# A change to a kernel

A Trainium2 kernel in Tile. Each change is traced through the code before it is run; then its result is given, and at the end why.

## The inputs

From the reference program:

~~~python
D_MODEL = 1024
BATCH = 1
SEQ = 512
DEPTH = 1
CHUNK = 64
LEFT_CHUNKS = 8
HEAD_DIM = 64
N_HEADS_A = 8
N_HEADS_B = 8
WIDTH_A = N_HEADS_A * HEAD_DIM
WIDTH_B = N_HEADS_B * HEAD_DIM
MAX_REL = 128
N_REL = 2 * MAX_REL + 1
QUERY_BLOCK = 128
D_FF = 2816
CONV_WIDTH = 3
IN_WIDTH = 3 * WIDTH_A + 3 * WIDTH_B + 2 * D_MODEL
EPS = 1e-6
kernel_name = "hybrid_chunked_stickbreaking_convglu_block"
_drawn_inputs = setup_inputs
def setup_inputs(seed: int = 0) -> dict:
    key = jax.random.key(seed)
    ks = jax.random.split(key, 16)
    f32 = jnp.float32
    nrm = lambda k, shape, scale: jax.random.normal(k, shape, f32) * scale
    return {
        "x": nrm(ks[0], (BATCH, SEQ, D_MODEL), 1.0),
        "norm1_g": 1.0 + nrm(ks[1], (DEPTH, D_MODEL), 0.02),
        "w_in": nrm(ks[2], (DEPTH, D_MODEL, IN_WIDTH), D_MODEL ** -0.5),
        "q_norm_g": 1.0 + nrm(ks[3], (DEPTH, HEAD_DIM), 0.02),
        "k_norm_g": 1.0 + nrm(ks[4], (DEPTH, HEAD_DIM), 0.02),
        "rel_bias": nrm(ks[5], (DEPTH, N_HEADS_A, N_REL), 0.2),
        "w_branch_a": nrm(ks[6], (DEPTH, WIDTH_A, D_MODEL), WIDTH_A ** -0.5),
        "w_branch_b": nrm(ks[7], (DEPTH, WIDTH_B, D_MODEL), WIDTH_B ** -0.5),
        "w_out": nrm(ks[8], (DEPTH, D_MODEL, D_MODEL), D_MODEL ** -0.5),
        "norm2_g": 1.0 + nrm(ks[9], (DEPTH, D_MODEL), 0.02),
        "w_ffn_up": nrm(ks[10], (DEPTH, D_MODEL, 2 * D_FF), D_MODEL ** -0.5),
        "ffn_conv_w": nrm(ks[11], (DEPTH, CONV_WIDTH, 2 * D_FF), CONV_WIDTH ** -0.5),
        "ffn_conv_b": nrm(ks[12], (DEPTH, 2 * D_FF), 0.01),
        "w_ffn_down": nrm(ks[13], (DEPTH, D_FF, D_MODEL), D_FF ** -0.5),
    }
def setup_inputs(seed=0):
    import zlib
    import numpy as np
    out = dict(_drawn_inputs(seed))
    spreads = {}
    factors = {'norm1_g': 5.496,
     'q_norm_g': 8.0,
     'k_norm_g': 8.0,
     'rel_bias': 4.946,
     'norm2_g': 3.915,
     'ffn_conv_b': 8.0}
    for name, (base, spread) in spreads.items():
        noise = np.random.default_rng([zlib.crc32(name.encode()), seed]).standard_normal(out[name].shape)
        drawn = base * np.exp(spread * noise) if base else spread * noise
        out[name] = __import__('jax').numpy.asarray(drawn.astype(out[name].dtype))
    for name, factor in factors.items():
        out[name] = (out[name] * factor).astype(out[name].dtype)
    return out
~~~

## The kernel

This version passes the check below.

~~~python
from contextlib import ExitStack
import concourse.bass as bass
import concourse.tile as tile
from concourse import mybir
from concourse.masks import make_identity
from concourse._compat import with_exitstack
F32 = mybir.dt.float32
F32R = mybir.dt.float32r
AF = mybir.ActivationFunctionType
ALU = mybir.AluOpType
AX = mybir.AxisListType
PSUM = bass.MemoryType.PSUM
P = 128
S = 512
D = 1024
NT = S // P
NK = D // P
DFF = 2816
NF = DFF // P
DH = 64
EPS = 1e-6
NEG = -3.0e38
R_G1 = 0
R_G2 = 8
R_QG = 16
R_KG = 17
R_CW = 18
R_CB = R_CW + 3 * 2 * NF
N_ROWS = R_CB + 2 * NF
HALF_ROWS = N_ROWS // 2
@with_exitstack
def block_kernel(ctx: ExitStack, tc: tile.TileContext, x, params, rbx, w_in,
                 w_ba, w_bb, w_out, w_up, w_down, out):
    nc = tc.nc
    V, A, G, PE, SP = nc.vector, nc.scalar, nc.gpsimd, nc.tensor, nc.sync
    wp = ctx.enter_context(tc.tile_pool(name="wp", bufs=2))
    cp = ctx.enter_context(tc.tile_pool(name="cp", bufs=1))
    A.preload_act_table_set("exp_and_others")
    WARM = 3
    ident = cp.tile([P, P], F32, tag="ident", name="ident")
    make_identity(nc, ident)
    par = cp.tile([P, N_ROWS], F32, tag="par", name="par")
    nhalf = cp.tile([P, 8], F32, tag="nhalf", name="nhalf")
    G.memset(nhalf, -0.5)
    qg8 = cp.tile([P, 1], F32, tag="qg8", name="qg8")
    reset = cp.tile([P, S], F32, tag="reset", name="reset")
    G.memset(reset, 0.0)
    G.affine_select(reset, reset, pattern=[[-1, S]], compare_op=ALU.is_gt, fill=1.0,
                    base=S - P - 1, channel_multiplier=1)
    def rstd_of(ss, n, width, name):
        r = cp.tile([P, 8], F32, tag="rs", name=name, bufs=4)
        V.tensor_scalar(r[:, :n], ss, 1.0 / width, EPS, op0=ALU.mult, op1=ALU.add)
        G.tensor_tensor(r[:, :n], r[:, :n], nhalf[:, :n], op=ALU.pow)
        return r
    w0 = w_in[0]
    def win_cols(c0):
        return [(slice(0, 256), w0[:, c0:c0 + 256].rearrange("(k p) c -> p k c", p=P))]
    def win_pair(p):
        return [(slice(0, 128), w0[:, 1536 + P * p:1664 + P * p].rearrange("(k p) c -> p k c", p=P)),
                (slice(128, 256), w0[:, 2048 + P * p:2176 + P * p].rearrange("(k p) c -> p k c", p=P))]
    def wup_pair(j):
        wu = w_up[0]
        return [(slice(0, 128), wu[:, P * j:P * j + P].rearrange("(k p) c -> p k c", p=P)),
                (slice(128, 256), wu[:, DFF + P * j:DFF + P * j + P].rearrange("(k p) c -> p k c", p=P))]
    def branch_half(w, i):
        return [(slice(0, 512), w[0][:, 512 * i:512 * i + 512].rearrange("(k p) c -> p k c", p=P))]
    def rows_pair(w, i):
        return [(slice(0, 1024), w[0][256 * i:256 * i + 256, :].rearrange("(k p) c -> p k c", p=P))]
    chunks = {}
    order = []
    def add(key, kn, views):
        chunks[key] = (kn, views)
        order.append(key)
    fill_order = ["qA0", "kA0", "vA0", "qA1", "kA1", "vA1", "gA0", "vB0", "gA1", "qkB0", "gA2", "qkB1",
                  "gA3", "vB1", "yA0", "qkB2", "yA1", "qkB3"]
    cols = {"qA": 0, "kA": 512, "vA": 1024, "vB": 2560, "gA": 3072}
    for key in fill_order:
        i = int(key[-1])
        if key.startswith("qkB"):
            add(key, 8, win_pair(i))
        elif key.startswith("yA"):
            add(key, 4, branch_half(w_ba, i))
        else:
            add(key, 8, win_cols(cols[key[:2]] + 256 * i))
    for i in range(4):
        add(f"gB{i}", 8, win_cols(4096 + 256 * i))
    for i in range(2):
        add(f"yB{i}", 4, branch_half(w_bb, i))
    for i in range(4):
        add(f"wo{i}", 2, rows_pair(w_out, i))
    for j in range(NF):
        add(f"up{j}", 8, wup_pair(j))
    for j in range(NF // 2):
        add(f"dn{j}", 2, rows_pair(w_down, j))
    raws, splits = {}, {}
    def load(i):
        if i < len(order):
            for _ in load_parts(i, 1):
                pass
    def load_parts(i, parts):
        key = order[i]
        kn, views = chunks[key]
        raw = wp.tile([P, 2048], F32, tag="raw", name=f"raw_{key}")
        r3 = raw.rearrange("p (k c) -> p k c", k=kn)
        n = kn // parts
        for j in range(parts):
            for sl, ap in views:
                SP.dma_start(r3[:, j * n:(j + 1) * n, sl], ap[:, j * n:(j + 1) * n, :])
            raws[i] = raw
            yield
    def split_gen(i, pieces):
        if i >= len(order):
            return
        key = order[i]
        kn, _ = chunks[key]
        raw = raws.pop(i)
        hi = wp.tile([P, 2048], F32R, tag="whi", name=f"whi_{key}")
        lo = wp.tile([P, 2048], F32R, tag="wlo", name=f"wlo_{key}")
        splits[key] = (hi.rearrange("p (k c) -> p k c", k=kn), lo.rearrange("p (k c) -> p k c", k=kn))
        w = 2048 // pieces
        for j in range(pieces):
            sl = slice(j * w, (j + 1) * w)
            A.copy(hi[:, sl], raw[:, sl])
            E = G if i < 3 and (i > 0 or j % 2) else V
            E.tensor_tensor(lo[:, sl], raw[:, sl], hi[:, sl].bitcast(F32), op=ALU.subtract)
            if j == pieces - 1:
                load(i + 2)
            yield
    pos = {k: i for i, k in enumerate(order)}
    def run_chunk(key, body, pieces=4):
        sp = split_gen(pos[key] + 1, pieces)
        hi, lo = splits.pop(key)
        for _ in body(hi, lo):
            next(sp, None)
            yield
        for _ in sp:
            pass
    def mm3(ps, sh, sl, mh, ml, first, last):
        PE.matmul(ps, sh, mh, start=first, stop=False)
        PE.matmul(ps, sh, ml, start=False, stop=False)
        PE.matmul(ps, sl, mh, start=False, stop=last)
    hth = cp.tile([P, NK, S], F32R, tag="hth", name="hth")
    htl = cp.tile([P, NK, S], F32R, tag="htl", name="htl")
    xs = cp.tile([P, NT, D], F32, tag="xs", name="xs")
    gb = cp.tile([P, D], F32, tag="gb", name="gb")
    ap_ctx = ExitStack()
    def apool(name):
        return ap_ctx.enter_context(tc.tile_pool(name=name, bufs=1))
    pool_v, pool_st, pool_qn, pool_pt, pool_wk, pool_o = [
        apool(n) for n in ("pv", "pst", "pqn", "ppt", "pwk", "po")]
    ps_ctx = ExitStack()
    pp = ps_ctx.enter_context(tc.tile_pool(name="pp", bufs=1, space=PSUM))
    def ptile(tag, bufs, name):
        return pp.tile([P, S], F32, tag=tag, name=name, bufs=bufs)
    NSC = 2
    SC = lambda n: ptile("sc", NSC, n)
    TR = lambda n: ptile("tr", 2, n)
    PV = lambda n: ptile("pv", 1, n)
    MM = lambda n: ptile("mm", 5 - NSC, n)
    def load_x(t):
        SP.dma_start(xs[:, t, :], x[0, t * P:(t + 1) * P, :])
    grow = pool_pt.tile([1, D], F32, tag="ptl", name="grow", bufs=2)
    prow = pool_o.tile([HALF_ROWS, 2, P], F32, tag="of", name="prow")
    SP.dma_start(grow, params[R_G1:R_G1 + 8, :].rearrange("r c -> (r c)").unsqueeze(0))
    load_x(0)
    first = load_parts(0, 2)
    next(first)
    load_x(1)
    next(first)
    for t in range(2, NT):
        load_x(t)
    load(1)
    for i in range(2):
        SP.dma_start(prow[:, i, :], params[i * HALF_ROWS:(i + 1) * HALF_ROWS, :])
    warm = pool_pt.tile([P, 1280], F32R, tag="pth", name="warm", bufs=2)
    V.memset(warm[:, 0:512].bitcast(F32), 0.0)
    pw = MM("warm")
    for i in range(WARM):
        PE.matmul(pw, warm[:, 0:P], warm[:, 0:512], start=True, stop=True)
    ones = pool_o.tile([1, P], F32, tag="oh", name="ones", bufs=4)
    V.memset(ones, 1.0)
    g1 = []
    for i in range(2):
        ps = SC(f"g1b{i}")
        PE.matmul(ps, ones, grow[:, i * 512:(i + 1) * 512], start=True, stop=True)
        g1.append(ps)
    def norm_T(src, xn, gain, t, psum, nm):
        ss = cp.tile([P, 1], F32, tag="ss", name=f"ss_{nm}{t}", bufs=4)
        dump = pool_st.tile([P, D], F32, tag="skh", name=f"dump_{nm}{t}", bufs=2)
        A.activation(dump, src, AF.Square, accum_out=ss)
        rs = rstd_of(ss, 1, D, f"rs_{nm}{t}")
        for b in range(2):
            cs = slice(b * 512, (b + 1) * 512)
            V.scalar_tensor_tensor(xn[:, cs], src[:, cs], rs[:, 0:1], gain[b], op0=ALU.mult, op1=ALU.mult)
            ps = psum(f"tp_{nm}{t}{b}")
            for k in range(4):
                PE.transpose(ps[:, k * P:(k + 1) * P], xn[:, (4 * b + k) * P:(4 * b + k + 1) * P], ident)
            p3 = ps.rearrange("p (k q) -> p k q", k=4)
            hv = hth[:, 4 * b:4 * b + 4, t * P:(t + 1) * P]
            A.copy(hv, p3)
            V.tensor_tensor(htl[:, 4 * b:4 * b + 4, t * P:(t + 1) * P], p3, hv.bitcast(F32), op=ALU.subtract)
    sp0 = split_gen(0, 4)
    for t in range(NT):
        xn = pool_qn.tile([P, D], F32, tag=("qn", "kn")[t % 2], name=f"xn1{t}")
        norm_T(xs[:, t, :], xn, g1, t, TR, "n1")
        if t == 0:
            for _ in sp0:
                pass
    kg = par[:, R_KG:R_KG + 1]
    for i in range(2):
        ps = TR(f"parT{i}")
        PE.transpose(ps[:, :HALF_ROWS], prow[:, i, :], ident[:HALF_ROWS, :HALF_ROWS])
        A.copy(par[:, i * HALF_ROWS:(i + 1) * HALF_ROWS], ps[:, :HALF_ROWS])
    V.tensor_scalar_mul(qg8, par[:, R_QG:R_QG + 1], 0.125)
    vts, qns, kns, stk = {}, {}, {}, {}
    def tok_groups(hi, lo, name, evac):
        for tp in range(2):
            ps = MM(f"{name}_{tp}")
            for j in range(2):
                t = 2 * tp + j
                o = ps[:, j * 256:(j + 1) * 256]
                for k in range(NK):
                    ts_ = slice(t * P, (t + 1) * P)
                    mm3(o, hth[:, k, ts_], htl[:, k, ts_], hi[:, k, :], lo[:, k, :], k == 0, k == NK - 1)
                if j == 1:
                    evac(tp, ps)
                yield
    def v_body(key):
        def body(hi, lo):
            vt = pool_v.tile([P, NT, 4, P], F32R, tag="v", name=f"v_{key}", bufs=2)
            vts[key] = vt
            def evac(tp, ps):
                p4 = ps.rearrange("p (t h d) -> p t h d", t=2, h=4)
                dst = vt[:, 2 * tp:2 * tp + 2]
                A.copy(dst[:, :, :, 0:DH], p4)
                V.tensor_tensor(dst[:, :, :, DH:P], p4, dst[:, :, :, 0:DH].bitcast(F32), op=ALU.subtract)
            yield from tok_groups(hi, lo, key, evac)
        return body
    def qk_body(key, store):
        def body(hi, lo):
            qn = pool_qn.tile([P, NT, 256], F32, tag="qn" if key[0] == "q" else "kn", name=f"n_{key}")
            store[key] = qn
            def evac(tp, ps):
                sq = pool_wk.tile([P, S], F32, tag="wa", name=f"sq_{key}{tp}", bufs=4)
                A.activation(sq, ps, AF.Square)
                ss = cp.tile([P, 8], F32, tag="ss8", name=f"ss_{key}{tp}", bufs=2)
                V.reduce_sum(ss, sq.rearrange("p (h d) -> p h d", d=DH), axis=AX.X)
                rs = rstd_of(ss, 8, DH, f"rs_{key}{tp}")
                V.tensor_tensor(qn[:, 2 * tp:2 * tp + 2, :].rearrange("p t (h d) -> p (t h) d", d=DH),
                                ps.rearrange("p (h d) -> p h d", d=DH),
                                rs.unsqueeze(2).to_broadcast([P, 8, DH]), op=ALU.mult)
            yield from tok_groups(hi, lo, key, evac)
        return body
    def stack_tiles(name):
        q = pool_st.tile([P, 2, S], F32R, tag="sq", name=f"sq_{name}", bufs=2)
        kh = pool_st.tile([P, 2, S], F32R, tag="skh", name=f"skh_{name}", bufs=2)
        kl = pool_st.tile([P, S], F32R, tag="skl", name=f"skl_{name}", bufs=2)
        stk[name] = (q, kh, kl)
        return q, kh, kl
    LO, HI = slice(0, 64), slice(64, 128)
    def stack_q(q, ps, scale):
        sc = lambda sl: scale if isinstance(scale, float) else scale[sl]
        for h, (own, oth) in enumerate(((LO, HI), (HI, LO))):
            A.activation(q[own, h, :], ps[own, :], AF.Copy, scale=sc(own))
            V.scalar_tensor_tensor(q[oth, h, :], ps[own, :], sc(own), q[own, h, :].bitcast(F32),
                                   op0=ALU.mult, op1=ALU.subtract)
    def stack_k(kh, kl, ps, scale):
        sc = lambda sl: scale if isinstance(scale, float) else scale[sl]
        for h, (own, oth) in enumerate(((LO, HI), (HI, LO))):
            A.activation(kh[own, h, :], ps[own, :], AF.Copy, scale=sc(own))
            V.scalar_tensor_tensor(kl[own, :], ps[own, :], sc(own), kh[own, h, :].bitcast(F32),
                                   op0=ALU.mult, op1=ALU.subtract)
            A.activation(kh[oth, h, :], ps[own, :], AF.Copy, scale=sc(own))
    def a_stack(half, i):
        name = f"A{2 * half + i}"
        q, kh, kl = stack_tiles(name)
        for src, which in ((qns[f"qA{half}"], 0), (kns[f"kA{half}"], 1)):
            ps = TR(f"qkT_{name}{which}")
            for t in range(NT):
                PE.transpose(ps[:, t * P:(t + 1) * P], src[:, t, i * P:(i + 1) * P], ident)
            if which == 0:
                stack_q(q, ps, qg8)
            else:
                stack_k(kh, kl, ps, kg)
    def feat_groups(hi, lo, name, n, kn, mh, ml, evac):
        for j in range(n):
            ps = MM(f"{name}_{j}")
            for k in range(kn):
                cs = slice(j * P, (j + 1) * P)
                mm3(ps, hi[:, k, cs], lo[:, k, cs], mh(k), ml(k), k == 0, k == kn - 1)
                if kn == 8 and k == 3:
                    yield
            evac(j, ps)
            yield
    hT_h = lambda k: hth[:, k, :]
    hT_l = lambda k: htl[:, k, :]
    def qkb_body(p):
        def body(hi, lo):
            q, kh, kl = stack_tiles(f"B{p}")
            def evac(j, ps):
                if j == 0:
                    stack_q(q, ps, 0.125)
                else:
                    stack_k(kh, kl, ps, 1.0)
            yield from feat_groups(hi, lo, f"qkB{p}", 2, NK, hT_h, hT_l, evac)
        return body
    mix = {}
    ots = {"A": [], "B": []}
    def gA_body(i):
        def body(hi, lo):
            if i == 0:
                mix["t"] = cp.tile([P, NK, S], F32, tag="xs", name="mixA")
            m = mix["t"]
            def evac(j, ps):
                A.copy(m[:, 2 * i + j, :], ps)
            yield from feat_groups(hi, lo, f"gA{i}", 2, NK, hT_h, hT_l, evac)
        return body
    def yA_body(i):
        def body(hi, lo):
            m = mix["t"]
            o = ots["A"]
            if i == 0:
                for f in range(0, NK, 2):
                    behind(A.activation(m[:, f:f + 2, :], m[:, f:f + 2, :], AF.Sigmoid), a_exps)
            def evac(j, ps):
                f = 4 * i + j
                V.tensor_tensor(m[:, f, :], ps, m[:, f, :], op=ALU.mult)
            yield from feat_groups(hi, lo, f"yA{i}", 4, 4, lambda k: o[k][0], lambda k: o[k][1], evac)
        return body
    gbs = {}
    def gB_body(i):
        def body(hi, lo):
            def evac(j, ps):
                if i < 2 and j == 0:
                    gbs["t"] = pool_qn.tile([P, 2, S], F32, tag=("qn", "kn")[i], name=f"gb{i}")
                if i < 2:
                    g = gbs["t"][:, j, :]
                else:
                    tag, bufs = (("tt", 2), ("wa", 4))[i - 2]
                    g = pool_wk.tile([P, S], F32, tag=tag, name=f"gb{i}{j}", bufs=bufs)
                b_sigs.append(A.activation(g, ps, AF.Sigmoid))
                gbs[2 * i + j] = g
            yield from feat_groups(hi, lo, f"gB{i}", 2, NK, hT_h, hT_l, evac)
        return body
    def fill_body(key):
        i = int(key[-1])
        if key.startswith("qkB"):
            return qkb_body(i)
        if key[0] == "v":
            return v_body(key)
        if key[0] in "qk":
            return qk_body(key, qns if key[0] == "q" else kns)
        return {"gA": gA_body, "yA": yA_body, "gB": gB_body}[key[:2]](i)
    fills = [(k, fill_body(k)) for k in order[1:order.index("yB0")]]
    done = set()
    def fill_gen():
        for key, body in fills:
            yield from ((key, None) for _ in run_chunk(key, body))
            done.add(key)
    fg = fill_gen()
    def fill_until(key):
        while key not in done:
            if next(fg, None) is None:
                break
    def head_state(br, h):
        return stk[f"{br}{h // 2}"], h % 2
    tts = {}
    def bias_tile(h):
        tt = pool_wk.tile([P, S], F32, tag="tt", name=f"tt{h}", bufs=2)
        src = bass.AP(rbx.tensor, h * 639, [[1, P], [1, S]])
        SP.dma_start(tt, src)
        G.memset(tt[0:64, 0:64], NEG)
        tts[h] = tt
    def qk(br, h, t):
        (q, kh, kl), i = head_state(br, h)
        n = (t + 1) * P
        own = (LO, HI)[i]
        ps = SC(f"s_{br}{h}{t}")
        ts_ = slice(t * P, (t + 1) * P)
        PE.matmul(ps[:, :n], q[:, i, ts_], kh[:, i, 0:n], start=True, stop=False)
        PE.matmul(ps[:, :n], q[own, i, ts_], kl[own, 0:n], start=False, stop=True)
        return ps
    def soft_a(h, t, ps):
        n = (t + 1) * P
        s = pool_wk.tile([P, S], F32, tag="wa", name=f"sA{h}{t}", bufs=4)
        st = cp.tile([P, 4], F32, tag="st", name=f"st{h}{t}", bufs=4)
        V.tensor_tensor_reduce(out=s[:, :n], in0=ps[:, :n], in1=tts[h][:, n - 1::-1], scale=1.0,
                               scalar=NEG, op0=ALU.add, op1=ALU.max, accum_out=st[:, 0:1])
        V.tensor_scalar_mul(st[:, 1:2], st[:, 0:1], -1.0)
        e = pool_wk.tile([P, S], F32, tag="wb", name=f"eA{h}{t}", bufs=4)
        a_exps.append(A.activation(e[:, :n], s[:, :n], AF.Exp, bias=st[:, 1:2], accum_out=st[:, 2:3]))
        del a_exps[:-4]
        V.reciprocal(st[:, 3:4], st[:, 2:3])
        V.tensor_scalar(e[:, :n], e[:, :n], st[:, 3:4], None, op0=ALU.mult)
        return e
    a_exps, b_sigs = [], []
    def behind(ins, others):
        for o in others:
            tc.add_manual_dep(ins.ins, o.ins.name, mybir.DependencyInfo(
                mybir.DependencyClass.NoSync, mybir.DependencyReason.DATA), reason="table order")
        return ins
    def soft_b(h, t, ps):
        n = (t + 1) * P
        a = pool_wk.tile([P, S], F32, tag="wa", name=f"aB{h}{t}", bufs=4)
        b = pool_wk.tile([P, S], F32, tag="wb", name=f"bB{h}{t}", bufs=4)
        ins = A.activation(a[:, :n], ps[:, :n], AF.Sigmoid, scale=-1.0)
        if h < 2:
            behind(ins, a_exps)
        A.activation(b[:, :n], ps[:, :n], AF.Sigmoid)
        ar = a[:, 1:n][:, ::-1]
        V.tensor_tensor_scan(ar, ar, reset[:, S - n:S - 1][:, ::-1], 1.0, op0=ALU.mult, op1=ALU.max)
        V.tensor_tensor(b[:, :n - 1], b[:, :n - 1], a[:, 1:n], op=ALU.mult)
        G.affine_select(b[:, n - P:n], b[:, n - P:n], pattern=[[-1, P]], compare_op=ALU.is_gt,
                        fill=0.0, base=0, channel_multiplier=1)
        return b
    OFF = {0: 0, 1: 512 - 128, 3: 896 - 384, 2: 1024 - 256}
    pts = {}
    def trans(br, h, t, e):
        if t == 0:
            pts[br, h] = (pool_pt.tile([P, 1280], F32R, tag="pth", name=f"pth_{br}{h}", bufs=2),
                          pool_pt.tile([P, 1280], F32R, tag="ptl", name=f"ptl_{br}{h}", bufs=2))
        ph, pl = pts[br, h]
        ps = TR(f"pT_{br}{h}{t}")
        for k in range(t + 1):
            PE.transpose(ps[:, k * P:(k + 1) * P], e[:, k * P:(k + 1) * P], ident)
        parts = [(0, t + 1)] if t < 3 else [(0, 3), (3, 4)]
        for k0, k1 in parts:
            o = OFF[k0] + t * P
            src = ps[:, k0 * P:k1 * P]
            n = k1 - k0
            def view(tl):
                if n == 1:
                    return tl[:, o:o + P]
                return bass.AP(tl.tensor, tl.offset + o, [list(tl.ap[0]), [384, n], [1, P]])
            if n > 1:
                src = src.rearrange("p (k q) -> p k q", q=P)
            A.copy(view(ph), src)
            V.tensor_tensor(view(pl), src, view(ph).bitcast(F32), op=ALU.subtract)
    def pv(br, h):
        ph, pl = pts.pop((br, h))
        vt = vts[f"v{br}{h // 4}"]
        ps = PV(f"pv_{br}{h}")
        for k in range(NT):
            o, n = OFF[k] + k * P, S - k * P
            for j, src in enumerate((ph, pl)):
                PE.matmul(ps[:, k * P:], vt[:, k, h % 4, :], src[:, o:o + n],
                          start=(k == 0 and j == 0), stop=(k == NT - 1 and j == 1))
        i = h % 2
        if i == 0:
            pv.o = pool_o.tile([P, S], F32, tag="of", name=f"of_{br}{h}", bufs=1)
        tmp = pool_wk.tile([P, S], F32, tag="wb", name=f"ot_{br}{h}", bufs=4)
        own, oth = ((LO, HI), (HI, LO))[i]
        A.copy(tmp[own, :], ps[oth, :])
        V.tensor_tensor(pv.o[own, :], ps[own, :], tmp[own, :], op=ALU.add)
        if i == 1:
            oh = pool_o.tile([P, S], F32R, tag="oh", name=f"oh_{br}{h}", bufs=4)
            ol = pool_o.tile([P, S], F32R, tag="ol", name=f"ol_{br}{h}", bufs=4)
            A.copy(oh, pv.o)
            V.tensor_tensor(ol, pv.o, oh.bitcast(F32), op=ALU.subtract)
            ots[br].append((oh, ol))
    steps = [("A", h, t) for h in range(8) for t in range(NT)] + \
            [("B", h, t) for h in range(8) for t in range(NT)]
    need = {("A", 0): "kA0", ("A", 4): "kA1", ("B", 0): "qkB0", ("B", 2): "qkB1",
            ("B", 4): "qkB2", ("B", 6): "qkB3"}
    need_v = {("A", 0): "vA0", ("A", 4): "vA1", ("B", 0): "vB0", ("B", 4): "vB1"}
    g0 = run_chunk("qA0", qk_body("qA0", qns))
    load(1) if 1 not in raws and "kA0" not in splits else None
    for _ in g0:
        pass
    fill_until("kA0")
    SP.dma_start(gb, params[R_G2:R_G2 + 8, :].rearrange("r c -> (r c)").unsqueeze(0).to_broadcast([P, D]))
    n_groups = 4 * (len(fills) - 1)
    LA = 3
    HP = 100
    emitted = 0
    pend = []
    def start_step(idx):
        br, h, t = steps[idx]
        if t == 0:
            if (br, h) in need:
                fill_until(need[br, h])
            if br == "A":
                if h % 4 == 0:
                    a_stack(h // 4, 0)
                    a_stack(h // 4, 1)
                bias_tile(h)
        with tc.high_priority(HP):
            ps = qk(br, h, t)
            e = soft_a(h, t, ps) if br == "A" else soft_b(h, t, ps)
        pend.append((br, h, t, e))
    for s in range(LA):
        start_step(s)
    for s in range(len(steps)):
        if s + LA < len(steps):
            start_step(s + LA)
        target = n_groups * (s + 1) / (len(steps) + 3)
        while emitted < target:
            next(fg, None)
            emitted += 1
        br, h, t, e = pend.pop(0)
        with tc.high_priority(HP):
            trans(br, h, t, e)
        if t == NT - 1:
            if (br, h) in need_v:
                fill_until(need_v[br, h])
            with tc.high_priority(HP):
                pv(br, h)
    for _ in fg:
        pass
    mxs, mxt = [], {}
    def yB_body(i):
        def body(hi, lo):
            o = ots["B"]
            m = mix["t"]
            def evac(j, ps):
                f = 4 * i + j
                g = gbs[f]
                V.tensor_tensor(g, ps, g, op=ALU.mult)
                V.tensor_tensor(m[:, f, :], g, m[:, f, :], op=ALU.add)
                if f % 4 == 0:
                    mxt["h"] = pool_v.tile([P, 4, S], F32R, tag="v", name=f"mh{f}", bufs=2)
                if f % 2 == 0:
                    mxt["l"] = pool_pt.tile([P, 2, S], F32R, tag=("pth", "ptl")[f // 2 % 2], name=f"ml{f}", bufs=2)
                mh, ml = mxt["h"][:, f % 4, :], mxt["l"][:, f % 2, :]
                A.copy(mh, m[:, f, :])
                V.tensor_tensor(ml, m[:, f, :], mh.bitcast(F32), op=ALU.subtract)
                mxs.append((mh, ml))
            yield from feat_groups(hi, lo, f"yB{i}", 4, 4, lambda k: o[k][0], lambda k: o[k][1], evac)
        return body
    for i in range(2):
        for _ in run_chunk(f"yB{i}", yB_body(i)):
            pass
    ps_ctx.close()
    fps = ctx.enter_context(tc.tile_pool(name="fps", bufs=4, space=PSUM))
    BANK = lambda n, i: fps.tile([P, S], F32, tag=f"b{i % 2}", name=n)
    behind(A.preload_act_table_set("silu_and_others"), b_sigs)
    x2 = cp.tile([P, NT, D], F32, tag="xs", name="x2")
    for t in range(NT):
        SP.dma_start(x2[:, t, :], x[0, t * P:(t + 1) * P, :])
    def rows_group(prefix, banks, src, n, fin, c, t, hi, lo):
        for hf in range(2):
            if c == 0:
                banks[t, hf] = BANK(f"{prefix}_{t}{hf}", t // 2)
            ps = banks[t, hf]
            for kk in range(2):
                sh, sl = src[2 * c + kk]
                ts_, cs = slice(t * P, (t + 1) * P), slice(hf * 512, (hf + 1) * 512)
                mm3(ps, sh[:, ts_], sl[:, ts_], hi[:, kk, cs], lo[:, kk, cs],
                    c == 0 and kk == 0, c == n - 1 and kk == 1)
            if c == n - 1:
                fin(t, hf, ps)
            yield
    def rows_product(prefix, n, src, fin):
        banks = {}
        def body(c):
            def b(hi, lo):
                for t in range(NT):
                    yield from rows_group(prefix, banks, src, n, fin, c, t, hi, lo)
            return b
        for c in range(n):
            for _ in run_chunk(f"{prefix}{c}", body(c)):
                pass
    def fin_out(t, hf, ps):
        cs = slice(hf * 512, (hf + 1) * 512)
        V.tensor_tensor(x2[:, t, cs], ps, x2[:, t, cs], op=ALU.add)
        if hf == 1:
            xn = (pool_qn if t < 2 else pool_st).tile([P, D], F32, tag=("qn", "kn", "sq", "sq")[t],
                                                      name=f"xn2{t}", bufs=1 if t < 2 else 2)
            norm_T(x2[:, t, :], xn, (gb[:, 0:512], gb[:, 512:1024]), t, lambda n: BANK(n, t // 2), "n2")
    banks = {}
    last = {}
    def wo_body(c):
        def body(hi, lo):
            last[c] = (hi, lo)
            for cc, tt in ([(c, range(NT))] if c < 2 else [(c, (0, 1))] if c == 2 else
                           [(3, (0, 1)), (2, (2, 3)), (3, (2, 3))]):
                for t in tt:
                    yield from rows_group("wo", banks, mxs, 4, fin_out, cc, t, *last[cc])
                if cc == 2 and c == 3:
                    yield "split"
        return body
    for c in range(3):
        for _ in run_chunk(f"wo{c}", wo_body(c)):
            pass
    hi, lo = splits.pop("wo3")
    sp = iter(())
    for y in wo_body(3)(hi, lo):
        if y == "split":
            sp = split_gen(pos["up0"], 4)
        next(sp, None)
    for _ in sp:
        pass
    ap_ctx.close()
    fp = ctx.enter_context(tc.tile_pool(name="fp", bufs=1))
    acts = []
    def conv(ps, tile_idx, tag):
        c = fp.tile([P, S], F32, tag=tag, name=f"cv{tile_idx}", bufs=2)
        cw = lambda j: par[:, R_CW + 2 * NF * j + tile_idx:R_CW + 2 * NF * j + tile_idx + 1]
        A.activation(c, ps, AF.Identity, scale=cw(2), bias=par[:, R_CB + tile_idx:R_CB + tile_idx + 1])
        V.scalar_tensor_tensor(c[:, 1:], ps[:, 0:S - 1], cw(1), c[:, 1:], op0=ALU.mult, op1=ALU.add)
        V.scalar_tensor_tensor(c[:, 2:], ps[:, 0:S - 2], cw(0), c[:, 2:], op0=ALU.mult, op1=ALU.add)
        return c
    def up_mm(ps, hi, lo, o, c0, c1):
        for k in range(NK):
            mm3(ps[:, c0:c1], hi[:, k, o:o + P], lo[:, k, o:o + P],
                hth[:, k, c0:c1], htl[:, k, c0:c1], k == 0, k == NK - 1)
            if k == 3:
                yield
        yield
    def up_fin(j, pg, pu, g=None):
        if g is None:
            g = conv(pg, j, "cg")
            A.activation(g, g, AF.Silu)
        u = conv(pu, NF + j, "cu")
        V.tensor_tensor(u, g, u, op=ALU.mult)
        ah = fp.tile([P, S], F32R, tag="acth", name=f"ah{j}", bufs=NF)
        al = fp.tile([P, S], F32R, tag="actl", name=f"al{j}", bufs=NF)
        A.copy(ah, u)
        V.tensor_tensor(al, u, ah.bitcast(F32), op=ALU.subtract)
        acts.append((ah, al))
    def up_body(j):
        def body(hi, lo):
            pg, pu = BANK(f"pg{j}", j - 1), BANK(f"pu{j}", j - 1)
            yield from up_mm(pg, hi, lo, 0, 0, S)
            g = conv(pg, j, "cg")
            A.activation(g, g, AF.Silu)
            yield from up_mm(pu, hi, lo, P, 0, S)
            up_fin(j, pg, pu, g)
        return body
    halves = []
    def up_first(j):
        def body(hi, lo):
            pg, pu = BANK(f"pg{j}", 0), BANK(f"pu{j}", 0)
            halves.append((hi, lo, pg, pu))
            yield from up_mm(pg, hi, lo, 0, 0, 256)
            yield from up_mm(pu, hi, lo, P, 0, 256)
            if j == 1:
                for i, (h, l, g, u) in enumerate(halves):
                    yield from up_mm(g, h, l, 0, 256, S)
                    yield from up_mm(u, h, l, P, 256, S)
                    up_fin(i, g, u)
        return body
    for j in range(NF):
        for _ in run_chunk(f"up{j}", up_first(j) if j < 2 else up_body(j), pieces=4 if j < 2 else 2):
            pass
    def fin_down(t, hf, ps):
        cs = slice(hf * 512, (hf + 1) * 512)
        V.tensor_tensor(x2[:, t, cs], ps, x2[:, t, cs], op=ALU.add)
        SP.dma_start(out[0, t * P:(t + 1) * P, cs], x2[:, t, cs])
    rows_product("dn", NF // 2, acts, fin_down)
def _layout(inputs):
    import numpy as np
    f = {k: np.ascontiguousarray(np.asarray(v)) for k, v in inputs.items()}
    g = f["q_norm_g"][0]
    k = f["k_norm_g"][0]
    params = np.concatenate([
        f["norm1_g"].reshape(8, P), f["norm2_g"].reshape(8, P),
        np.concatenate([g, g])[None], np.concatenate([k, k])[None],
        f["ffn_conv_w"].reshape(3 * 2 * NF, P), f["ffn_conv_b"].reshape(2 * NF, P)], axis=0)
    idx = np.clip(np.arange(639) - 127, -128, 128) + 128
    rbx = f["rel_bias"][0][:, idx]
    arrays = {"x": f["x"], "params": params, "rbx": rbx, "w_in": f["w_in"],
              "w_ba": f["w_branch_a"], "w_bb": f["w_branch_b"], "w_out": f["w_out"],
              "w_up": f["w_ffn_up"], "w_down": f["w_ffn_down"]}
    return {n: np.ascontiguousarray(a) for n, a in arrays.items()}
def kernel(**inputs):
    import concourse.bacc as bacc
    from concourse.bass_utils import run_bass_kernel_spmd
    arrays = _layout(inputs)
    nc = bacc.Bacc("TRN2", target_bir_lowering=False, num_devices=1)
    args = [nc.dram_tensor(f"in_{n}", a.shape, mybir.dt.from_np(a.dtype), kind="ExternalInput").ap()
            for n, a in arrays.items()]
    out = nc.dram_tensor("out", (1, S, D), F32, kind="ExternalOutput").ap()
    with tile.TileContext(nc, schedule_with_timeline_sim=True) as tc:
        block_kernel(tc, *args, out)
    r = run_bass_kernel_spmd(nc, [{f"in_{n}": a for n, a in arrays.items()}], core_ids=[0])
    return r.results[0]["out"]
~~~

## The check

Each version is built for the chip and then run in the instruction-level simulator with its race detector on. The run must end, and the outputs must be finite and agree with the reference within bounds. A version can fail by a data race, a semaphore race, a deadlock, NaN or inf, wrong values, a read of memory that it has not written, or a refusal by the build. The simulator fills memory that was never written with NaN and refuses most reads of bytes that still belong to an earlier tile. Tile gives a tile its slot at its first write; tiles of one tag take their slots in the order in which the code first writes them, while other ready work may be reordered; a deadlock over slots is found when the kernel is built.

## Change 1, to the kernel above

~~~diff
--- before.py
+++ after.py
@@ -20,26 +20,45 @@
 DH = 64
 EPS = 1e-6
 NEG = -3.0e38
-R_G1 = 0
-R_G2 = 8
-R_QG = 16
-R_KG = 17
-R_CW = 18
-R_CB = R_CW + 3 * 2 * NF
-N_ROWS = R_CB + 2 * NF
-HALF_ROWS = N_ROWS // 2
+C_G1 = 0
+C_QG = 8
+C_KG = 9
+C_CW = 10
+C_CB = C_CW + 3 * 2 * NF
+N_PAR = C_CB + 2 * NF
+def _chunks():
+    cols = {"qA": 0, "kA": 512, "vA": 1024, "vB": 2560, "gA": 3072, "gB": 4096}
+    keys = ["qA0", "kA0", "vA0", "qA1", "kA1", "vA1", "gA0", "vB0", "gA1", "qkB0", "gA2", "qkB1",
+            "gA3", "vB1", "yA0", "qkB2", "yA1", "qkB3", "gB0", "gB1", "gB2", "gB3", "yB0", "yB1"]
+    res = []
+    for key in keys:
+        i = int(key[-1])
+        if key.startswith("qkB"):
+            res.append((key, NK, [("w_in", 0, 1536 + P * i, P), ("w_in", 0, 2048 + P * i, P)]))
+        elif key[0] == "y":
+            res.append((key, 4, [("w_branch_a" if key[1] == "A" else "w_branch_b", 0, 512 * i, 512)]))
+        else:
+            res.append((key, NK, [("w_in", 0, cols[key[:2]] + 256 * i, 256)]))
+    for i in range(4):
+        res.append((f"wo{i}", 2, [("w_out", 256 * i, 0, D)]))
+    for j in range(NF):
+        res.append((f"up{j}", NK, [("w_ffn_up", 0, P * j, P), ("w_ffn_up", 0, DFF + P * j, P)]))
+    for j in range(NF // 2):
+        res.append((f"dn{j}", 2, [("w_ffn_down", 256 * j, 0, D)]))
+    return res
+CHUNKS = _chunks()
 @with_exitstack
-def block_kernel(ctx: ExitStack, tc: tile.TileContext, x, params, rbx, w_in,
-                 w_ba, w_bb, w_out, w_up, w_down, out):
+def block_kernel(ctx: ExitStack, tc: tile.TileContext, x, xt, params, g2, rbx, wts, out):
     nc = tc.nc
     V, A, G, PE, SP = nc.vector, nc.scalar, nc.gpsimd, nc.tensor, nc.sync
     wp = ctx.enter_context(tc.tile_pool(name="wp", bufs=2))
     cp = ctx.enter_context(tc.tile_pool(name="cp", bufs=1))
+    par = cp.tile([P, N_PAR], F32, tag="par", name="par")
+    A.dma_start(par, params)
     A.preload_act_table_set("exp_and_others")
-    WARM = 3
+    WARM = 8
     ident = cp.tile([P, P], F32, tag="ident", name="ident")
     make_identity(nc, ident)
-    par = cp.tile([P, N_ROWS], F32, tag="par", name="par")
     nhalf = cp.tile([P, 8], F32, tag="nhalf", name="nhalf")
     G.memset(nhalf, -0.5)
     qg8 = cp.tile([P, 1], F32, tag="qg8", name="qg8")
@@ -52,67 +71,21 @@
         V.tensor_scalar(r[:, :n], ss, 1.0 / width, EPS, op0=ALU.mult, op1=ALU.add)
         G.tensor_tensor(r[:, :n], r[:, :n], nhalf[:, :n], op=ALU.pow)
         return r
-    w0 = w_in[0]
-    def win_cols(c0):
-        return [(slice(0, 256), w0[:, c0:c0 + 256].rearrange("(k p) c -> p k c", p=P))]
-    def win_pair(p):
-        return [(slice(0, 128), w0[:, 1536 + P * p:1664 + P * p].rearrange("(k p) c -> p k c", p=P)),
-                (slice(128, 256), w0[:, 2048 + P * p:2176 + P * p].rearrange("(k p) c -> p k c", p=P))]
-    def wup_pair(j):
-        wu = w_up[0]
-        return [(slice(0, 128), wu[:, P * j:P * j + P].rearrange("(k p) c -> p k c", p=P)),
-                (slice(128, 256), wu[:, DFF + P * j:DFF + P * j + P].rearrange("(k p) c -> p k c", p=P))]
-    def branch_half(w, i):
-        return [(slice(0, 512), w[0][:, 512 * i:512 * i + 512].rearrange("(k p) c -> p k c", p=P))]
-    def rows_pair(w, i):
-        return [(slice(0, 1024), w[0][256 * i:256 * i + 256, :].rearrange("(k p) c -> p k c", p=P))]
-    chunks = {}
-    order = []
-    def add(key, kn, views):
-        chunks[key] = (kn, views)
-        order.append(key)
-    fill_order = ["qA0", "kA0", "vA0", "qA1", "kA1", "vA1", "gA0", "vB0", "gA1", "qkB0", "gA2", "qkB1",
-                  "gA3", "vB1", "yA0", "qkB2", "yA1", "qkB3"]
-    cols = {"qA": 0, "kA": 512, "vA": 1024, "vB": 2560, "gA": 3072}
-    for key in fill_order:
-        i = int(key[-1])
-        if key.startswith("qkB"):
-            add(key, 8, win_pair(i))
-        elif key.startswith("yA"):
-            add(key, 4, branch_half(w_ba, i))
-        else:
-            add(key, 8, win_cols(cols[key[:2]] + 256 * i))
-    for i in range(4):
-        add(f"gB{i}", 8, win_cols(4096 + 256 * i))
-    for i in range(2):
-        add(f"yB{i}", 4, branch_half(w_bb, i))
-    for i in range(4):
-        add(f"wo{i}", 2, rows_pair(w_out, i))
-    for j in range(NF):
-        add(f"up{j}", 8, wup_pair(j))
-    for j in range(NF // 2):
-        add(f"dn{j}", 2, rows_pair(w_down, j))
+    order = [key for key, _, _ in CHUNKS]
     raws, splits = {}, {}
-    def load(i):
-        if i < len(order):
-            for _ in load_parts(i, 1):
-                pass
-    def load_parts(i, parts):
-        key = order[i]
-        kn, views = chunks[key]
-        raw = wp.tile([P, 2048], F32, tag="raw", name=f"raw_{key}")
-        r3 = raw.rearrange("p (k c) -> p k c", k=kn)
-        n = kn // parts
+    def load(i, parts=1):
+        if i >= len(order):
+            return
+        if i not in raws:
+            raws[i] = wp.tile([P, 2048], F32, tag="raw", name=f"raw_{order[i]}")
+        n = 2048 // parts
         for j in range(parts):
-            for sl, ap in views:
-                SP.dma_start(r3[:, j * n:(j + 1) * n, sl], ap[:, j * n:(j + 1) * n, :])
-            raws[i] = raw
-            yield
+            SP.dma_start(raws[i][:, j * n:(j + 1) * n], wts[i, :, j * n:(j + 1) * n])
     def split_gen(i, pieces):
         if i >= len(order):
             return
         key = order[i]
-        kn, _ = chunks[key]
+        kn = CHUNKS[i][1]
         raw = raws.pop(i)
         hi = wp.tile([P, 2048], F32R, tag="whi", name=f"whi_{key}")
         lo = wp.tile([P, 2048], F32R, tag="wlo", name=f"wlo_{key}")
@@ -142,7 +115,6 @@
     hth = cp.tile([P, NK, S], F32R, tag="hth", name="hth")
     htl = cp.tile([P, NK, S], F32R, tag="htl", name="htl")
     xs = cp.tile([P, NT, D], F32, tag="xs", name="xs")
-    gb = cp.tile([P, D], F32, tag="gb", name="gb")
     ap_ctx = ExitStack()
     def apool(name):
         return ap_ctx.enter_context(tc.tile_pool(name=name, bufs=1))
@@ -157,33 +129,31 @@
     TR = lambda n: ptile("tr", 2, n)
     PV = lambda n: ptile("pv", 1, n)
     MM = lambda n: ptile("mm", 5 - NSC, n)
+    def load_xt(t, h=None):
+        sl = slice(0, D) if h is None else slice(512 * h, 512 * h + 512)
+        SP.dma_start(xs[:, t, sl], xt[t, :, sl])
+    xtok = [pool_pt.tile([P, 1280], F32, tag=("pth", "ptl")[t % 2], name=f"xtok{t}", bufs=2)[:, 0:D]
+            for t in range(NT)]
     def load_x(t):
-        SP.dma_start(xs[:, t, :], x[0, t * P:(t + 1) * P, :])
-    grow = pool_pt.tile([1, D], F32, tag="ptl", name="grow", bufs=2)
-    prow = pool_o.tile([HALF_ROWS, 2, P], F32, tag="of", name="prow")
-    SP.dma_start(grow, params[R_G1:R_G1 + 8, :].rearrange("r c -> (r c)").unsqueeze(0))
-    load_x(0)
-    first = load_parts(0, 2)
-    next(first)
-    load_x(1)
-    next(first)
-    for t in range(2, NT):
+        SP.dma_start(xtok[t], x[0, t * P:(t + 1) * P, :])
+    raws[0] = wp.tile([P, 2048], F32, tag="raw", name="raw_first")
+    def load_q(j):
+        SP.dma_start(raws[0][:, j * 512:(j + 1) * 512], wts[0, :, j * 512:(j + 1) * 512])
+    load_xt(0, 0)
+    load_q(0)
+    load_xt(0, 1)
+    for j in range(1, 4):
+        load_q(j)
+    for t in range(1, NT):
+        load_xt(t)
+    load(1, 2)
+    for t in range(NT):
         load_x(t)
-    load(1)
-    for i in range(2):
-        SP.dma_start(prow[:, i, :], params[i * HALF_ROWS:(i + 1) * HALF_ROWS, :])
-    warm = pool_pt.tile([P, 1280], F32R, tag="pth", name="warm", bufs=2)
-    V.memset(warm[:, 0:512].bitcast(F32), 0.0)
-    pw = MM("warm")
+    warm = pool_o.tile([P, S], F32R, tag="oh", name="warm", bufs=4)
+    V.memset(warm.bitcast(F32), 0.0)
+    pw = TR("warm")
     for i in range(WARM):
-        PE.matmul(pw, warm[:, 0:P], warm[:, 0:512], start=True, stop=True)
-    ones = pool_o.tile([1, P], F32, tag="oh", name="ones", bufs=4)
-    V.memset(ones, 1.0)
-    g1 = []
-    for i in range(2):
-        ps = SC(f"g1b{i}")
-        PE.matmul(ps, ones, grow[:, i * 512:(i + 1) * 512], start=True, stop=True)
-        g1.append(ps)
+        PE.matmul(pw, warm[:, 0:P], warm, start=True, stop=True)
     def norm_T(src, xn, gain, t, psum, nm):
         ss = cp.tile([P, 1], F32, tag="ss", name=f"ss_{nm}{t}", bufs=4)
         dump = pool_st.tile([P, D], F32, tag="skh", name=f"dump_{nm}{t}", bufs=2)
@@ -199,23 +169,47 @@
             hv = hth[:, 4 * b:4 * b + 4, t * P:(t + 1) * P]
             A.copy(hv, p3)
             V.tensor_tensor(htl[:, 4 * b:4 * b + 4, t * P:(t + 1) * P], p3, hv.bitcast(F32), op=ALU.subtract)
+    g1 = par[:, C_G1:C_G1 + NK]
+    def xt_split(t, k0, k1, E):
+        n = k1 - k0
+        src = xs[:, t, :].rearrange("p (k q) -> p k q", k=NK)[:, k0:k1, :]
+        E.tensor_tensor(src, src, g1[:, k0:k1].unsqueeze(2).to_broadcast([P, n, P]), op=ALU.mult)
+        hv = hth[:, k0:k1, t * P:(t + 1) * P]
+        A.copy(hv, src)
+        V.tensor_tensor(htl[:, k0:k1, t * P:(t + 1) * P], src, hv.bitcast(F32), op=ALU.subtract)
     sp0 = split_gen(0, 4)
-    for t in range(NT):
-        xn = pool_qn.tile([P, D], F32, tag=("qn", "kn")[t % 2], name=f"xn1{t}")
-        norm_T(xs[:, t, :], xn, g1, t, TR, "n1")
-        if t == 0:
-            for _ in sp0:
-                pass
-    kg = par[:, R_KG:R_KG + 1]
-    for i in range(2):
-        ps = TR(f"parT{i}")
-        PE.transpose(ps[:, :HALF_ROWS], prow[:, i, :], ident[:HALF_ROWS, :HALF_ROWS])
-        A.copy(par[:, i * HALF_ROWS:(i + 1) * HALF_ROWS], ps[:, :HALF_ROWS])
-    V.tensor_scalar_mul(qg8, par[:, R_QG:R_QG + 1], 0.125)
+    xt_split(0, 0, 4, V)
+    next(sp0)
+    xt_split(0, 4, 8, V)
+    for _ in sp0:
+        pass
+    for t in range(1, NT):
+        xt_split(t, 0, 8, V if t < 2 else G)
+    cols = cp.tile([P, 3, NT], F32, tag="cols", name="cols")
+    rstd, nrstd, epsq = (cols[:, i, :] for i in range(3))
+    def norm1(t):
+        c = slice(t, t + 1)
+        ss = cp.tile([P, 1], F32, tag="ss", name=f"ss1{t}", bufs=4)
+        dump = pool_st.tile([P, D], F32, tag="skh", name=f"dump1{t}", bufs=2)
+        A.activation(dump, xtok[t], AF.Square, accum_out=ss)
+        V.tensor_scalar(ss, ss, 1.0 / D, EPS, op0=ALU.mult, op1=ALU.add)
+        G.tensor_tensor(rstd[:, c], ss, nhalf[:, 0:1], op=ALU.pow)
+        V.tensor_scalar_mul(epsq[:, c], ss, EPS)
+        V.tensor_scalar_mul(nrstd[:, c], rstd[:, c], -1.0)
+    def norm1_row():
+        ps = PV("rrow")
+        for t in range(NT):
+            PE.matmul(ps[:, t * P:(t + 1) * P], rstd[:, t:t + 1].to_broadcast([P, P]), ident,
+                      start=True, stop=True)
+        r = cp.tile([P, D], F32, tag="gb", name="rrow")
+        A.copy(r[:, 0:S], ps)
+        return r[:, 0:S]
+    kg = par[:, C_KG:C_KG + 1]
+    V.tensor_scalar_mul(qg8, par[:, C_QG:C_QG + 1], 0.125)
     vts, qns, kns, stk = {}, {}, {}, {}
     def tok_groups(hi, lo, name, evac):
         for tp in range(2):
-            ps = MM(f"{name}_{tp}")
+            ps = (SC if name == "kA0" else MM)(f"{name}_{tp}")
             for j in range(2):
                 t = 2 * tp + j
                 o = ps[:, j * 256:(j + 1) * 256]
@@ -231,9 +225,12 @@
             vts[key] = vt
             def evac(tp, ps):
                 p4 = ps.rearrange("p (t h d) -> p t h d", t=2, h=4)
-                dst = vt[:, 2 * tp:2 * tp + 2]
-                A.copy(dst[:, :, :, 0:DH], p4)
-                V.tensor_tensor(dst[:, :, :, DH:P], p4, dst[:, :, :, 0:DH].bitcast(F32), op=ALU.subtract)
+                for j in range(2):
+                    t = 2 * tp + j
+                    hv = vt[:, t, :, 0:DH]
+                    A.activation(hv, p4[:, j], AF.Copy, scale=rstd[:, t:t + 1])
+                    V.scalar_tensor_tensor(vt[:, t, :, DH:P], p4[:, j], rstd[:, t:t + 1], hv.bitcast(F32),
+                                           op0=ALU.mult, op1=ALU.subtract)
             yield from tok_groups(hi, lo, key, evac)
         return body
     def qk_body(key, store):
@@ -245,7 +242,11 @@
                 A.activation(sq, ps, AF.Square)
                 ss = cp.tile([P, 8], F32, tag="ss8", name=f"ss_{key}{tp}", bufs=2)
                 V.reduce_sum(ss, sq.rearrange("p (h d) -> p h d", d=DH), axis=AX.X)
-                rs = rstd_of(ss, 8, DH, f"rs_{key}{tp}")
+                rs = cp.tile([P, 8], F32, tag="rs", name=f"rs_{key}{tp}", bufs=4)
+                V.scalar_tensor_tensor(rs.rearrange("p (t h) -> p t h", t=2), ss.rearrange("p (t h) -> p t h", t=2),
+                                       1.0 / DH, epsq[:, 2 * tp:2 * tp + 2].unsqueeze(2).to_broadcast([P, 2, 4]),
+                                       op0=ALU.mult, op1=ALU.add)
+                G.tensor_tensor(rs, rs, nhalf, op=ALU.pow)
                 V.tensor_tensor(qn[:, 2 * tp:2 * tp + 2, :].rearrange("p t (h d) -> p (t h) d", d=DH),
                                 ps.rearrange("p (h d) -> p h d", d=DH),
                                 rs.unsqueeze(2).to_broadcast([P, 8, DH]), op=ALU.mult)
@@ -301,7 +302,9 @@
                 if j == 0:
                     stack_q(q, ps, 0.125)
                 else:
-                    stack_k(kh, kl, ps, 1.0)
+                    kf = pool_wk.tile([P, S], F32, tag="wa", name=f"kf{p}", bufs=4)
+                    V.tensor_tensor(kf, ps, rrow, op=ALU.mult)
+                    stack_k(kh, kl, kf, 1.0)
             yield from feat_groups(hi, lo, f"qkB{p}", 2, NK, hT_h, hT_l, evac)
         return body
     mix = {}
@@ -312,7 +315,7 @@
                 mix["t"] = cp.tile([P, NK, S], F32, tag="xs", name="mixA")
             m = mix["t"]
             def evac(j, ps):
-                A.copy(m[:, 2 * i + j, :], ps)
+                V.tensor_tensor(m[:, 2 * i + j, :], ps, rrow, op=ALU.mult)
             yield from feat_groups(hi, lo, f"gA{i}", 2, NK, hT_h, hT_l, evac)
         return body
     def yA_body(i):
@@ -338,7 +341,8 @@
                 else:
                     tag, bufs = (("tt", 2), ("wa", 4))[i - 2]
                     g = pool_wk.tile([P, S], F32, tag=tag, name=f"gb{i}{j}", bufs=bufs)
-                b_sigs.append(A.activation(g, ps, AF.Sigmoid))
+                V.tensor_tensor(g, ps, rrow, op=ALU.mult)
+                b_sigs.append(A.activation(g, g, AF.Sigmoid))
                 gbs[2 * i + j] = g
             yield from feat_groups(hi, lo, f"gB{i}", 2, NK, hT_h, hT_l, evac)
         return body
@@ -403,10 +407,10 @@
         n = (t + 1) * P
         a = pool_wk.tile([P, S], F32, tag="wa", name=f"aB{h}{t}", bufs=4)
         b = pool_wk.tile([P, S], F32, tag="wb", name=f"bB{h}{t}", bufs=4)
-        ins = A.activation(a[:, :n], ps[:, :n], AF.Sigmoid, scale=-1.0)
+        ins = A.activation(a[:, :n], ps[:, :n], AF.Sigmoid, scale=nrstd[:, t:t + 1])
         if h < 2:
             behind(ins, a_exps)
-        A.activation(b[:, :n], ps[:, :n], AF.Sigmoid)
+        A.activation(b[:, :n], ps[:, :n], AF.Sigmoid, scale=rstd[:, t:t + 1])
         ar = a[:, 1:n][:, ::-1]
         V.tensor_tensor_scan(ar, ar, reset[:, S - n:S - 1][:, ::-1], 1.0, op0=ALU.mult, op1=ALU.max)
         V.tensor_tensor(b[:, :n - 1], b[:, :n - 1], a[:, 1:n], op=ALU.mult)
@@ -463,12 +467,12 @@
     need = {("A", 0): "kA0", ("A", 4): "kA1", ("B", 0): "qkB0", ("B", 2): "qkB1",
             ("B", 4): "qkB2", ("B", 6): "qkB3"}
     need_v = {("A", 0): "vA0", ("A", 4): "vA1", ("B", 0): "vB0", ("B", 4): "vB1"}
-    g0 = run_chunk("qA0", qk_body("qA0", qns))
-    load(1) if 1 not in raws and "kA0" not in splits else None
-    for _ in g0:
+    for t in range(NT):
+        norm1(t)
+    rrow = norm1_row()
+    for _ in run_chunk("qA0", qk_body("qA0", qns)):
         pass
     fill_until("kA0")
-    SP.dma_start(gb, params[R_G2:R_G2 + 8, :].rearrange("r c -> (r c)").unsqueeze(0).to_broadcast([P, D]))
     n_groups = 4 * (len(fills) - 1)
     LA = 3
     HP = 100
@@ -534,6 +538,8 @@
     fps = ctx.enter_context(tc.tile_pool(name="fps", bufs=4, space=PSUM))
     BANK = lambda n, i: fps.tile([P, S], F32, tag=f"b{i % 2}", name=n)
     behind(A.preload_act_table_set("silu_and_others"), b_sigs)
+    gb = cp.tile([P, D], F32, tag="gb", name="gb")
+    SP.dma_start(gb, g2.to_broadcast([P, D]))
     x2 = cp.tile([P, NT, D], F32, tag="xs", name="x2")
     for t in range(NT):
         SP.dma_start(x2[:, t, :], x[0, t * P:(t + 1) * P, :])
@@ -595,8 +601,8 @@
     acts = []
     def conv(ps, tile_idx, tag):
         c = fp.tile([P, S], F32, tag=tag, name=f"cv{tile_idx}", bufs=2)
-        cw = lambda j: par[:, R_CW + 2 * NF * j + tile_idx:R_CW + 2 * NF * j + tile_idx + 1]
-        A.activation(c, ps, AF.Identity, scale=cw(2), bias=par[:, R_CB + tile_idx:R_CB + tile_idx + 1])
+        cw = lambda j: par[:, C_CW + 2 * NF * j + tile_idx:C_CW + 2 * NF * j + tile_idx + 1]
+        A.activation(c, ps, AF.Identity, scale=cw(2), bias=par[:, C_CB + tile_idx:C_CB + tile_idx + 1])
         V.scalar_tensor_tensor(c[:, 1:], ps[:, 0:S - 1], cw(1), c[:, 1:], op0=ALU.mult, op1=ALU.add)
         V.scalar_tensor_tensor(c[:, 2:], ps[:, 0:S - 2], cw(0), c[:, 2:], op0=ALU.mult, op1=ALU.add)
         return c
@@ -650,18 +656,22 @@
     rows_product("dn", NF // 2, acts, fin_down)
 def _layout(inputs):
     import numpy as np
-    f = {k: np.ascontiguousarray(np.asarray(v)) for k, v in inputs.items()}
+    f = {k: np.asarray(v) for k, v in inputs.items()}
+    x = f["x"]
     g = f["q_norm_g"][0]
     k = f["k_norm_g"][0]
     params = np.concatenate([
-        f["norm1_g"].reshape(8, P), f["norm2_g"].reshape(8, P),
-        np.concatenate([g, g])[None], np.concatenate([k, k])[None],
-        f["ffn_conv_w"].reshape(3 * 2 * NF, P), f["ffn_conv_b"].reshape(2 * NF, P)], axis=0)
+        f["norm1_g"].reshape(NK, P), np.concatenate([g, g])[None], np.concatenate([k, k])[None],
+        f["ffn_conv_w"].reshape(3 * 2 * NF, P), f["ffn_conv_b"].reshape(2 * NF, P)], axis=0).T
     idx = np.clip(np.arange(639) - 127, -128, 128) + 128
     rbx = f["rel_bias"][0][:, idx]
-    arrays = {"x": f["x"], "params": params, "rbx": rbx, "w_in": f["w_in"],
-              "w_ba": f["w_branch_a"], "w_bb": f["w_branch_b"], "w_out": f["w_out"],
-              "w_up": f["w_ffn_up"], "w_down": f["w_ffn_down"]}
+    wts = np.empty((len(CHUNKS), P, 2048), np.float32)
+    for i, (_, kn, parts) in enumerate(CHUNKS):
+        views = [f[name][0][r0:r0 + kn * P, c0:c0 + n] for name, r0, c0, n in parts]
+        w = views[0] if len(views) == 1 else np.concatenate(views, axis=1)
+        wts[i] = w.reshape(kn, P, 2048 // kn).transpose(1, 0, 2).reshape(P, 2048)
+    arrays = {"x": x, "xt": x[0].reshape(NT, P, NK, P).transpose(0, 3, 2, 1).reshape(NT, P, D),
+              "params": params, "g2": f["norm2_g"], "rbx": rbx, "wts": wts}
     return {n: np.ascontiguousarray(a) for n, a in arrays.items()}
 def kernel(**inputs):
     import concourse.bacc as bacc
~~~

### Trace

**Step 1. Hunks in order.**
- Constants: `R_*` becomes `C_*`, `N_PAR` = 10+132+44 = 186; the `CHUNKS` table is new.
- Signature: `x, xt, params, g2, rbx, wts, out`. `par` is loaded by one DMA on the ACT queue; `WARM` = 8.
- Loading: `load(i, parts)` reads `wts[i]`, tag `raw`; `load_parts` is gone.
- Prologue: `xs` now holds transposed x, `xtok` takes tags `pth`/`ptl`, `warm` moves to `oh` and TR. `grow`, `prow`, `ones` are gone.
- `xt_split`, `norm1`, `norm1_row`, tile `cols`; `rrow` takes tag `gb` and PSUM tag `pv`.
- `tok_groups`: `kA0` uses SC. `v_body`, `qk_body`, `qkb_body`, `gA_body`, `gB_body`, `soft_b` apply the deferred norm.
- `gb` is created late. `conv` gets new indices. `_layout` builds `xt`, transposed `params`, `wts`, `g2`.

**Step 2. Do arguments and host layouts match?** The `arrays` order is x, xt, params, g2, rbx, wts, then `out`, which is the signature's order. `params` is concatenated as 8+1+1+132+44 = 186 rows and transposed to [128, 186], the shape of `par`. Conv tap j, tile i is column 10+44j+i, and bias is 142+i; both agree with `cw` and `C_CB`. `xt[t, p, k*128+q]` is x[t*128+q, k*128+p], so `xs[:, t, :]` viewed as (k q) has features on partitions. `g1[p, k]` is norm1_g[128k+p]. These agree.

**Step 3. Weight chunks.** `wts[i]` is w reshaped (kn, P, 2048//kn), transposed to (P, kn, c). First, qA0: rows 0..1023, columns 0..255, kn = 8, c = 256. Middle, yA1: 512 rows, columns 512..1023, kn = 4, c = 512. wo3: rows 768..1023, kn = 2, c = 1024. qkB3: columns 1920 and 2432, 128 each, concatenated to 256. Last, dn10: rows 2560..2815. Key order equals the old `order`, and `split_gen` views with the same `kn`, so the consumers see the old layout.

**Step 4. Is each raw chunk loaded once and completely?** `raws[0]` is written by `load_q(0..3)`, 512 columns each, covering 2048. `load(1, 2)` finds 1 absent, makes the second slot and writes two halves of 1024. `split_gen(0)` pops 0 and ends with `load(2)`, which takes slot 0 after its readers. The qA0 run splits 1 and loads 3. The removed conditional `load(1)` is no longer needed. No index is loaded twice, since each `load(i+2)` follows one `split_gen(i)`.

**Step 5. Tile slots in the prologue.** `xtok` 0 and 2 take the two `pth` slots, 1 and 3 the two `ptl` slots. Their readers are the Square in `norm1`, emitted before any `trans`; the `pts` tiles then wait for releases that depend on nothing later. `warm` is the first of four `oh` slots, fully written by the memset before the matmuls read it. TR `warm` is followed by the `a_stack` uses of TR. SC for kA0 at tp = 0, 1 uses the two `sc` slots; `evac` releases them before step scores need them. Banks remain 2+2+1+3 = 8.

**Step 6. Can the `gb` tag lock up?** `rrow` is first written by `A.copy(r[:, 0:S], ps)` before qA0. Its last readers are the gB evacuations, emitted before yB. `gb` is first written after that by `SP.dma_start(gb, ...)`. The weights gB needs had their DMAs emitted much earlier, so SP waiting for that slot withholds nothing gB needs. The wo and later loads come from `split_gen` calls that follow program order as well. Only 512 of `rrow`'s 1024 columns are written, and only those are returned.

**Step 7. Space.** wp: 49152. cp: 512+744+32+4+2048+128+3·16384+4096+16+64+64+48 = 56908. Attention pools: pv 16384, pst 20480, pqn 8192, ppt 20480, pwk 20480, po 18432, total 104448. The sum is 210508 bytes against about 208 KiB. Rounding of the small tiles to 32 bytes adds a few hundred at most. It fits. The fp pool, 8192+90112 = 98304, replaces 104448.

**Step 8. `norm1` and `norm1_row`.** For t = 0..3, `ss` becomes mean+EPS, `rstd[:, t]` = ss^-0.5, `epsq` = EPS·ss, `nrstd` = -rstd; all twelve columns of `cols` are written before a reader is emitted. The row matmul gives out[m, n] = Σ_k rstd[k]·ident[k, n] = rstd[n] on every m. Its stationary operand is a [P, 1] column read with step 0 over 128 columns, partitions coming from dim 0 with one row step. The four `start=True` matmuls write disjoint columns of one bank; the Trainium skill's PSUM page says the flag clears bits and not data, and none accumulates, so all 512 columns survive. fp32 operands keep the precision.

**Step 9. Is the deferred scale complete and single?** A queries and keys: u/sqrt(mean u² + EPS/r²), and EPS/r² is `epsq`. The rs view (t h) = 2×4 matches `ps`, two token tiles of four heads. V, both branches: `scale=rstd[:, t:t+1]` with t = 2tp+j, tokens on partitions. B keys: multiplied by `rrow` over tokens on the free axis. B queries remain unscaled in `stack_q` and are scaled in both sigmoids by rstd/nrstd of query tile t. gA and gB are multiplied by `rrow` before Sigmoid. Every consumer of the unnormalized first `hth` is covered; the second norm goes through the unchanged `norm_T` with `gb`.

**Step 10. Operand legality.** `xt_split` on G touches only `xs` and `par`, SBUF both; the skill's rule that GpSimd cannot reach PSUM is kept. The pow on [P, 1] is SBUF. VectorE products `ps`×`rrow` have one PSUM input. In `stack_k` with `kf`, `kf[own]` and `kh[own]` start on the same partition, so the hang condition for differing quadrants does not arise. Shapes in `v_body`: [P, 4, 64] for all three. In-place `src` multiply is elementwise on identical patterns.

**Step 11. Does `kf` in `wa` (four slots) create a cycle?** `kf` is written and consumed inside one `evac`; its predecessors in the tag are score tiles finished inside `soft_a` or `soft_b`. No holder needs a later `wa` tile. The long-lived gB3 tiles come after every qkB chunk. No cycle results.

**Step 12. In-place Sigmoid in gB.** `g` is written by V, then A reads and writes it; Tile orders this through tile accesses. `b_sigs` still holds the ACT instruction, so the silu preload remains behind it.

**Step 13. Weighing.** No fault was followed to a failure. The riskiest new access is the broadcast stationary operand in `norm1_row`, together with the shared `gb` slot. The first closes on `rstd[:, t:t+1].to_broadcast([P, P]), ident`, the second on the late `gb = cp.tile(...)` after all gB readers. The forecast is a pass, with remaining doubt over builder acceptance of that operand.

Verdict before the run: it passes the check (chance of passing: 86 in 100).

### Result

The version passed the check.

## Why change 1 passed

A near version read memory that it had not written, or went out of bounds:

~~~text
RuntimeError: Attempt to read data for sbuf tensor cols_160 (id: 24) accessed memory that's uninitialized
~~~

From that version to this one:

~~~diff
--- before.py
+++ after.py
@@ -468,9 +468,9 @@
             ("B", 4): "qkB2", ("B", 6): "qkB3"}
     need_v = {("A", 0): "vA0", ("A", 4): "vA1", ("B", 0): "vB0", ("B", 4): "vB1"}
-    for _ in run_chunk("qA0", qk_body("qA0", qns)):
-        pass
     for t in range(NT):
         norm1(t)
     rrow = norm1_row()
+    for _ in run_chunk("qA0", qk_body("qA0", qns)):
+        pass
     fill_until("kA0")
     n_groups = 4 * (len(fills) - 1)
~~~

The riskiest point is the new statistic behind the deferred norm. `qk_body` no longer adds a constant EPS: its `evac` reads `epsq[:, 2 * tp:2 * tp + 2]`, a view of the tile `cols`, whose `epsq` columns are written only by `V.tensor_scalar_mul(epsq[:, c], ss, EPS)` in `norm1`. The dependency therefore rests on emission order. A read emitted before any write has no writer to wait for.

Here `for t in range(NT): norm1(t)` and `rrow = norm1_row()` come before `run_chunk("qA0", qk_body("qA0", qns))`. All four columns of `rstd`, `nrstd` and `epsq` have a writer before the first reader.

The near version emitted the qA0 run first. Its message names `cols_160` as uninitialized, a tile that only `norm1` writes. In that run the qA0 evacuation's `epsq` operand is the only reader of `cols` emitted ahead of `norm1`, so the pair is likely that one, though the message names no instruction. The rule comes from the code and the message: the simulator refuses most reads of bytes never written, this one included. What a chip would read there is not run.

The other risks close too: `gb` is first written after the last `rrow` reader, and the scales reach every consumer of the unnormalized `hth`.

The trace in hindsight. The forecast was right. Step 8 decided it with "all twelve columns of `cols` are written before a reader is emitted", and step 6 places `rrow` "before qA0". Step 8 did not name the qA0 evacuation as the first reader, nor quote the loop's position, and the closing step ranked the broadcast operand and the `gb` slot as riskier than this order. The recounted sums hold: 186 parameter columns, 56908 bytes for cp, 104448 for the attention pools, 210508 in all, eight banks. The pass settles the doubt about the builder accepting the `to_broadcast` stationary operand, for build and simulator only. Step 8's remark on fp32 precision rested on no printed line, but the values agreed.

To carry over. When a change defers a normalization into evacuation code, find the first emitted reader of each statistic column and check that the loop writing it is emitted earlier, since Tile cannot order a read behind a write that comes later in the code.
